# A change to a kernel

A Trainium2 kernel in Tile. Each change is traced through the code before it is run; then its result is given, and at the end why.

## The inputs

From the reference program:

~~~python
D_MODEL = 1024
BATCH = 1
SEQ = 1024
DEPTH = 2
DEC_BATCH = 8
DEC_SEQ = 8
PAST_LEN = 512
PAGE_SIZE = 128
N_META = 16
N_A_LAYERS = DEPTH // 2
N_B_LAYERS = DEPTH - N_A_LAYERS
H_A = 8
DK_A = D_MODEL // (2 * H_A)
DV_A = D_MODEL // H_A
CHUNK_A = 64
GATE_CAP = 15.0
H_B = 16
DH_B = D_MODEL // H_B
Q_BLOCK = 128
D_FF = -(-8 * D_MODEL // (3 * 256)) * 256
EPS = 1e-6
kernel_name = 'fox_mlstm_yoco_step'
_drawn_inputs = setup_inputs
def setup_inputs(seed: int = 0) -> dict:
    key = jax.random.key(seed)
    ks = jax.random.split(key, 32)
    f32 = jnp.float32
    n_pages = PAST_LEN // PAGE_SIZE
    n_phys = (DEC_BATCH * n_pages * 5) // 4
    HK, HV, HD = H_A * DK_A, H_A * DV_A, H_B * DH_B
    def nrm(k, shape, scale=1.0):
        return jax.random.normal(k, shape, f32) * scale
    def gain(k, shape):
        return 1.0 + 0.05 * jax.random.normal(k, shape, f32)
    page_table = jax.random.permutation(ks[8], n_phys)[:DEC_BATCH * n_pages].reshape(DEC_BATCH, n_pages).astype(jnp.int32)
    return {
        'x_prompt': nrm(ks[0], (BATCH, SEQ, D_MODEL)),
        'x_sample': nrm(ks[1], (DEC_BATCH, DEC_SEQ, D_MODEL)),
        'state_C': nrm(ks[2], (N_A_LAYERS, DEC_BATCH, H_A, DK_A, DV_A), 0.5),
        'state_n': nrm(ks[3], (N_A_LAYERS, DEC_BATCH, H_A, DK_A), 0.5),
        'state_m': nrm(ks[4], (N_A_LAYERS, DEC_BATCH, H_A)),
        'cache_k': nrm(ks[5], (n_phys, PAGE_SIZE, H_B, DH_B)),
        'cache_v': nrm(ks[6], (n_phys, PAGE_SIZE, H_B, DH_B)),
        'cache_logf': jax.nn.log_sigmoid(3.0 + nrm(ks[7], (n_phys, PAGE_SIZE, H_B))),
        'page_table': page_table,
        'meta_tokens': nrm(ks[9], (N_META, D_MODEL)),
        'norm_a': gain(ks[10], (N_A_LAYERS, D_MODEL)),
        'w_in_a': nrm(ks[11], (N_A_LAYERS, D_MODEL, 2 * HK + 2 * HV + 2 * H_A), D_MODEL ** -0.5),
        'b_ig_a': nrm(ks[12], (N_A_LAYERS, H_A), 0.5),
        'b_fg_a': 3.0 + nrm(ks[13], (N_A_LAYERS, H_A), 0.5),
        'mh_norm_a': gain(ks[14], (N_A_LAYERS, H_A, DV_A)),
        'w_out_a': nrm(ks[15], (N_A_LAYERS, HV, D_MODEL), HV ** -0.5),
        'norm_kv': gain(ks[16], (D_MODEL,)),
        'w_kvf': nrm(ks[17], (D_MODEL, 2 * HD + H_B), D_MODEL ** -0.5),
        'b_fg_b': 3.0 + nrm(ks[18], (H_B,), 0.5),
        'k_norm_b': gain(ks[19], (DH_B,)),
        'norm_b': gain(ks[20], (N_B_LAYERS, D_MODEL)),
        'w_qo_b': nrm(ks[21], (N_B_LAYERS, D_MODEL, HD + D_MODEL), D_MODEL ** -0.5),
        'q_norm_b': gain(ks[22], (N_B_LAYERS, DH_B)),
        'w_out_b': nrm(ks[23], (N_B_LAYERS, HD, D_MODEL), HD ** -0.5),
        'norm_ffn': gain(ks[24], (DEPTH, D_MODEL)),
        'w_gate_up': nrm(ks[25], (DEPTH, D_MODEL, 2 * D_FF), D_MODEL ** -0.5),
        'w_down': nrm(ks[26], (DEPTH, D_FF, D_MODEL), D_FF ** -0.5),
        'norm_final': gain(ks[27], (D_MODEL,)),
    }
def setup_inputs(seed=0):
    import zlib
    import numpy as np
    out = dict(_drawn_inputs(seed))
    spreads = {}
    factors = {'cache_logf': 2.945, 'norm_b': 8.0, 'q_norm_b': 8.0}
    for name, (base, spread) in spreads.items():
        noise = np.random.default_rng([zlib.crc32(name.encode()), seed]).standard_normal(out[name].shape)
        drawn = base * np.exp(spread * noise) if base else spread * noise
        out[name] = __import__('jax').numpy.asarray(drawn.astype(out[name].dtype))
    for name, factor in factors.items():
        out[name] = (out[name] * factor).astype(out[name].dtype)
    return out
~~~

## The kernel

This version passes the check below. Parts that the changes do not touch are left out, as marked.

~~~python
from contextlib import ExitStack
import concourse.bass as bass
import concourse.tile as tile
from concourse import mybir
from concourse.masks import make_identity
F32 = mybir.dt.float32
F32R = mybir.dt.float32r
I32 = mybir.dt.int32
AF = mybir.ActivationFunctionType
ALU = mybir.AluOpType
AX = mybir.AxisListType
PSUM = bass.MemoryType.PSUM
DRAM = bass.MemoryType.DRAM
P = 128
D = 1024
KT = D // P
NB, NQ = 8, 8
NS = NB * NQ
NM = 16
SEQ = 1024
T0 = NS + NM
T = T0 + SEQ
NP = NM + SEQ
TT = [(0, T0)] + [(T0 + P * i, T0 + P * (i + 1)) for i in range(SEQ // P)]
NT = len(TT)
GRP = [(0, 1, 2), (3, 4, 5), (6, 7, 8)]
TS = [(TT[g[0]][0], TT[g[-1]][1]) for g in GRP]
SL = max(b - a for a, b in TS)
HA, DK, DV = 8, 64, 128
HB, DH = 16, 64
DFF = 2816
NF = DFF // P
PAGE, NPG = 128, 4
PAST = PAGE * NPG
EPS = 1e-6
CAP = 15.0
# ... lines 37 to 42 stand in the diff
        self.n = 0
    def pool(self, name, bufs=1, **kw):
        if kw.get("space") is not DRAM:
            kw.setdefault("reuse_waits", "tile")
        return self.tc.tile_pool(name=name, bufs=bufs, **kw)
    def uid(self, s):
        self.n += 1
        return f"{s}_{self.n}"
    def mm3(self, ps, sh, sl, mh, ml, first, last):
        mm = self.nc.tensor.matmul
        mm(ps, sh, mh, start=first, stop=False)
        mm(ps, sh, ml, start=False, stop=False)
        mm(ps, sl, mh, start=False, stop=last)
    def consts(self):
        nc, I = self.nc, self.I
        c = self.ctx.enter_context(self.pool("const"))
        self.dram = self.ctx.enter_context(self.tc.tile_pool(name="scr", bufs=1, space=DRAM))
# ... lines 60 to 62 left out
        self.ones = c.tile([P, P], F32, name="ones")
        nc.vector.memset(self.ones, 1.0)
        self.eps = c.tile([P, 1], F32, name="eps")
        nc.vector.memset(self.eps, EPS)
        self.gain = c.tile([P, NG], F32, name="gain")
# ... lines 68 to 70 left out
        with self.pool("g0") as gp, self.pool("g0p", space=PSUM) as pp:
            rows = gp.tile([NG, P], F32, name="grows")
            for at, src, n in (
                (G_A, I["norm_a"][0], 8), (G_F, I["norm_ffn"].rearrange("l d -> (l d)"), 16),
                (G_KV, I["norm_kv"], 8), (G_B, I["norm_b"][0], 8), (G_FIN, I["norm_final"], 8),
                (G_MH, I["mh_norm_a"][0].rearrange("h d -> (h d)"), 8),
            ):
                nc.scalar.dma_start(rows[at : at + n, :], src.rearrange("(k p) -> k p", p=P))
            ps = pp.tile([P, NG], F32, name="gps")
            nc.tensor.transpose(ps, rows, self.ident[:NG, :NG])
            nc.vector.tensor_copy(self.gain, ps)
    def wpools(self, ctx, raw, split, **side):
        self.wp = ctx.enter_context(self.pool(self.uid("wpool"), **(side or {"side": "right"})))
        self.wbufs = (raw, split)
    def load_w(self, pieces, g=None, nk=KT, keep=None):
        nc = self.nc
        n = sum(p.shape[1] for p in pieces)
        new = lambda pool, nm, dt, bufs: pool.tile([P, max(nk * n, self.wmin)], dt, name=self.uid(nm), tag=nm, bufs=bufs)[
            :, : nk * n].rearrange("p (k n) -> p k n", k=nk)
        if self.slots:
            x = self.slot
            cut = lambda t: t[:, : nk * n].rearrange("p (k n) -> p k n", k=nk)
            raw = cut(self.slots[x % 2])
            self.slot += 1
        else:
            raw = new(self.wp, "wraw", F32, self.wbufs[0])
        if self.slots and not keep:
            hi, lo = (cut(self.slots[y]) for y in (2 + x % 4, 6 + x % 4))
        else:
            pool, bufs = (keep, 1) if keep else (self.wp, self.wbufs[1])
            hi, lo = (new(pool, nm, F32R, bufs) for nm in ("whi", "wlo"))
        o = 0
        for p in pieces:
            w = p.shape[1]
            nc.sync.dma_start(raw[:, :, o : o + w], p.rearrange("(k p) n -> p k n", p=P))
            o += w
        if g is None:
            self.split(raw, hi, lo)
        else:
            for k in range(nk):
                gk = self.gain[:, g + k : g + k + 1]
                nc.scalar.activation(hi[:, k], raw[:, k], AF.Copy, scale=gk)
                nc.vector.scalar_tensor_tensor(out=lo[:, k], in0=raw[:, k], scalar=gk, in1=hi[:, k].bitcast(F32),
                                               op0=ALU.mult, op1=ALU.subtract)
        return hi, lo
    def split(self, src, hi, lo):
        self.nc.scalar.copy(hi, src)
        self.nc.vector.tensor_tensor(out=lo, in0=src, in1=hi.bitcast(F32), op=ALU.subtract)
    def log_sigmoid(self, pool, x, shape, tag):
# ... lines 120 to 128 left out
        nc.vector.tensor_scalar(out=w, in0=q, scalar1=2.0 / 17, scalar2=2.0 / 15, op0=ALU.mult, op1=ALU.add)
        for k in (13, 11, 9, 7, 5, 3, 1):
            nc.vector.tensor_tensor(out=w, in0=w, in1=q, op=ALU.mult)
            nc.vector.tensor_scalar(out=w, in0=w, scalar1=2.0 / k, scalar2=None, op0=ALU.add)
        nc.vector.tensor_tensor(out=w, in0=w, in1=z, op=ALU.mult)
        nc.vector.scalar_tensor_tensor(out=x, in0=x, scalar=0.0, in1=w, op0=ALU.min, op1=ALU.subtract)
    def new_x(self, t):
        n = TS[t][1] - TS[t][0]
        self.X[t] = tuple(
            self.xp.tile([P, KT, n], F32R, name=self.uid(f"x{t}{s}"), tag=f"x{t}{s}") for s in "hl"
        )
        return self.X[t]
    def x_tile(self, i, k):
        t = i // 3
        o = TS[t][0]
        a, b = TT[i][0] - o, TT[i][1] - o
        xh, xl = self.X[t]
        return xh[:, k, a:b], xl[:, k, a:b]
    def fm_cols(self, ps, wh, wl, t):
        xh, xl = self.X[t]
        for k in range(KT):
            self.mm3(ps, wh[:, k, :], wl[:, k, :], xh[:, k, :], xl[:, k, :], k == 0, k == KT - 1)
    def tm_proj(self, pieces, g, pp, tag, bufs, evac, then=None):
        n = sum(p.shape[1] for p in pieces)
        halves = [
            self.load_w([p[z * 512 : (z + 1) * 512] for p in pieces], None if g is None else g + 4 * z, nk=4)
            for z in range(2)
        ]
        for i, (t0, t1) in enumerate(TT):
            m = t1 - t0
            ps = pp.tile([P, 512], F32, name=self.uid("tmps"), tag=tag, bufs=bufs)
            for k in range(KT):
                wh, wl = halves[k // 4]
                xh, xl = self.x_tile(i, k)
                self.mm3(ps[:m, :n], xh, xl, wh[:, k % 4, :], wl[:, k % 4, :], k == 0, k == KT - 1)
            evac(i, m, ps)
            if then and i % 3 == 2:
                then(i // 3)
    def add_sq(self, H, t, m, sp, x):
        nc = self.nc
        t0, t1 = TS[t]
        n = t1 - t0
        if x == 0:
            self.sums[t] = sp.tile([P, SL], F32, name=self.uid("ns"), tag="ns", bufs=2)
            nc.scalar.activation(self.sums[t][:, :n], H[t][:, m], AF.Square)
            return
        sq = sp.tile([P, SL], F32, name=self.uid("nq"), tag="nq", bufs=2)[:, :n]
# ... lines 176 to 182 stand in the diff
        ps = pp.tile([P, 512], F32, name=self.uid("nps"), tag="n")
        nc.tensor.matmul(ps[:, :n], self.ones, self.sums[t][:, :n], start=True, stop=True)
        r = sp.tile([P, SL], F32, name=self.uid("nr"), tag="nr")[:, :n]
        nc.scalar.activation(r, ps[:, :n], AF.Sqrt, scale=1.0 / D, bias=self.eps)
        for i in GRP[t]:
            yield
            rs = r[:, TT[i][0] - t0 : TT[i][1] - t0]
            nc.vector.reciprocal(rs, rs)
# ... lines 191 to 197 stand in the diff
                for k in range(2):
                    nc.vector.scalar_tensor_tensor(
                        out=y[:, k], in0=H[t][:, 2 * z + k], scalar=self.gain[:, g + 2 * z + k : g + 2 * z + k + 1],
                        in1=r, op0=ALU.mult, op1=ALU.mult)
# ... lines 202 to 207 stand in the diff
        self.hD = self.dram.tile([P, KT, T], F32, name="hD")
        self.X = {}
        self.wmin = 0
        self.slots = None
        cy, cb = ExitStack(), ExitStack()
        with ExitStack() as c1:
            self.xp = c1.enter_context(self.pool("x"))
            with ExitStack() as c2:
                vp = c2.enter_context(self.pool("vH"))
                vt = [vp.tile([P, 3 * HA * (DV + 1)], F32, name=f"vA{t}") for t in range(3)]
                heads = self.phase_a(vt)
                H = [v[:, : KT * (t1 - t0)].rearrange("p (k n) -> p k n", k=KT) for v, (t0, t1) in zip(vt, TS)]
                self.mlp(H, I["w_out_a"][0], 0, heads, cb)
            ys = cy.enter_context(self.pool("yS")).tile([P, KT, T0], F32, name="yS")
            self.phase_b(ys, cy.enter_context(self.pool("wg7")), cb)
            self.attend_prompt(ys)
            cy.close()
            hp = c1.enter_context(self.pool("H"))
            H = [hp.tile([P, KT, t1 - t0], F32, name=f"Ht{t}") for t, (t0, t1) in enumerate(TS)]
            self.mlp(H, I["w_out_b"][0], 1)
    def mlp(self, H, w, l, heads=None, cb=None):
        nc = self.nc
# ... lines 230 to 235 stand in the diff
            wp = cw.enter_context(self.pool(self.uid("slots"), side="right"))
            self.slot = 0
            slots = {x: wp.tile([P, max(self.wmin, KT * P)], F32 if x < 2 else F32R, name=self.uid("slot"))
                     for x in (range(10) if cb else (*range(2, 10), 0, 1))}
            with ExitStack() as c:
                gp = c.enter_context(self.pool(self.uid("gh")))
                wp = c.enter_context(self.pool(self.uid("wo")))
                pp = c.enter_context(self.pool(self.uid("po"), bufs=3, space=PSUM))
                load = lambda e, t: e.dma_start(H[t], self.hD[:, :, TS[t][0] : TS[t][1]])
                ws = []
                for m in range(KT):
                    cut = lambda a: a[:, : KT * P].rearrange("p (k n) -> p k n", k=KT)
                    if cb:
                        raw = wp.tile([P, KT, P], F32, name=self.uid("woraw"), tag="raw", bufs=1) if m < 4 else cut(slots[m % 2])
                    else:
                        raw = cut(slots[1 - m % 2])
                    nc.sync.dma_start(raw, w[:, m * P : (m + 1) * P].rearrange("(k p) n -> p k n", p=P))
                    if (m < 4) == bool(cb):
                        both = wp.tile([P, 2, KT, P], F32R, name=self.uid("wo2"), tag="both", bufs=4)
                        ws.append((both[:, 0], both[:, 1]))
                    else:
                        ws.append((cut(slots[2 + m % 4]), cut(slots[6 + m % 4])))
                    self.split(raw, *ws[m])
                    t = m // 3
                    if m in (1, 4, 7) and (t == 0 or not heads):
                        load(nc.gpsimd if heads else nc.sync, t)
                def unit(t, m, x):
                    n = TS[t][1] - TS[t][0]
                    ps = pp.tile([P, 512], F32, name=self.uid("pops"), tag="po")
# ... lines 265 to 271 stand in the diff
                    for x in range(3):
                        unit(0, x, x)
                        for _ in range(2):
                            gate(1)
                    while gate(1):
                        pass
                    load(nc.gpsimd, 1)
                    H2 = [2]
                    for t, m in ((0, 3), (1, 0), (1, 1), (0, 4), (1, 2), (0, 5), (1, 3), (0, 6), (1, 4), (0, 7), (1, 5),
                                 (1, 6), (1, 7)):
                        unit(t, m, m)
                        if not gate(2) and H2:
                            load(nc.gpsimd, H2.pop())
                    run = (x for t in range(2) for x in norm(t))
                else:
                    for m in range(KT):
                        unit(0, m, m)
                    run = norm(0)
                    for m in range(KT):
                        unit(1, m, m)
                        next(run, None)
# ... lines 293 to 318 stand in the diff
        return f
    return deco
@_add(Net)
def load_x(self):
    nc, I = self.nc, self.I
    with self.pool("lx", bufs=2) as lp, self.pool("lxp", bufs=2, space=PSUM) as pp:
        gr = lp.tile([P, D], F32, name="gr", bufs=1)
        nc.scalar.dma_start(gr, I["norm_a"][0].partition_broadcast(P))
        for i, (t0, t1) in enumerate(TT):
            n = t1 - t0
            if i % 3 == 0:
                self.new_x(i // 3)
            xin = lp.tile([P, D], F32, name="xin", bufs=3)
# ... lines 332 to 336 left out
            xn = lp.tile([P, D], F32, name="xn")
            r = lp.tile([P, 2], F32, name="r0")
            nc.scalar.activation(xn[:n], xin[:n], AF.Square, accum_out=r[:n, 0:1])
            nc.scalar.activation(r[:n, 1:2], r[:n, 0:1], AF.Sqrt, scale=1.0 / D, bias=self.eps[:n])
            nc.vector.reciprocal(r[:n, 1:2], r[:n, 1:2])
            nc.vector.scalar_tensor_tensor(out=xn[:n], in0=xin[:n], scalar=r[:n, 1:2], in1=gr[:n], op0=ALU.mult,
                                           op1=ALU.mult)
            hs = lp.tile([P, KT, P], F32, name="hs")
            for g in range(2):
                ks = slice(4 * g, 4 * g + 4)
# ... lines 347 to 350 left out
                o = t0 - TS[i // 3][0]
                xh, xl = self.X[i // 3]
                self.split(ps[:, :, :n], xh[:, ks, o : o + n], xl[:, ks, o : o + n])
# ... lines 354 to 357 left out
                (nc.scalar.copy if g else nc.vector.tensor_copy)(hs[:, ks, :n], ps[:, :, :n])
            nc.gpsimd.dma_start(self.hD[:, :, t0:t1], hs[:, :, :n])
@_add(Net)
def phase_a(self, vt):
    nc, I, O = self.nc, self.I, self.O
    w_in = I["w_in_a"][0]
    qkD = self.dram.tile([8, P, T], F32, name="qkD")
    ogD = self.dram.tile([8, P, T], F32, name="ogD")
    v = lambda i: vt[i // 3][:, i % 3 * HA * (DV + 1) : (i % 3 + 1) * HA * (DV + 1)].rearrange(
        "p (h d) -> p h d", h=HA)
    with ExitStack() as c3:
# ... lines 369 to 373 left out
        self.fin = (tm, den, ssq)
# ... lines 375 to 381 left out
        with ExitStack() as cw, self.pool("ppA0", bufs=4, space=PSUM) as pp:
            self.wpools(cw, 3, 4)
            self.load_x()
            for c in (3, 0, 1, 2):
                c0 = 2 * HA * DK + 256 * c
# ... lines 387 to 392 left out
        pp = c3.enter_context(self.pool("ppA", bufs=2, space=PSUM))
        self.wpools(c3, 2, 3, side="left")
        self.cache_prep()
        def qk_out():
            for m in range(8):
                wh, wl = self.load_w([w_in[:, m * P : (m + 1) * P]])
# ... lines 399 to 413 left out
        def gates_out():
            get = lambda m: self.load_w([w_in[:, (16 + m) * P : (17 + m) * P]])
            ws = [get(0)]
            for m in range(8):
                wh, wl = ws[m]
                for t, (t0, t1) in enumerate(TS):
                    n = t1 - t0
                    ps = pp.tile([P, 512], F32, name=self.uid("mmA"), tag="mmA")
                    xh, xl = self.X[t]
# ... lines 423 to 432 left out
        def heads(gp, pp, tag="gh", op=None):
            ready = []
            todo = [(t, h) for t in (0, 1, 2) for h in left[t]]
            def ahead():
# ... lines 437 to 454 left out
    nc, I = self.nc, self.I
# ... lines 456 to 468 left out
        on = sp.tile([P, PAST], F32, name="cso")
        ps = pp.tile([P, 512], F32, name="csps")
        for n in range(NPG):
            nc.tensor.transpose(ps[:, n * P : n * P + P], lp[:, n].rearrange("p b h -> p (b h)"), self.ident)
        nc.scalar.activation(lt, ps, AF.Copy, scale=-1.0)
# ... lines 474 to 480 left out
    nc, I, O = self.nc, self.I, self.O
    tm, den, ssq = self.fin
    if True:
        bias = kp.tile([P, 16], F32, name="gbias")
# ... lines 485 to 593 left out
    nc, I, O = self.nc, self.I, self.O
# ... lines 595 to 597 left out
        for _ in range(n):
# ... lines 599 to 606 left out
        load = lambda i: self.chunk_load(i, sets[i % 3], *args)
# ... lines 608 to 663 left out
    ps = pp.tile([P, P], F32, name="nnp", tag="cps")
# ... lines 665 to 671 left out
def chunk_load(self, i, rp, pp, kp, C, v, qkD, eD, wD, tm, eb=None):
    nc = self.nc
    t0, t1 = TT[i]
# ... lines 675 to 685 left out
    return dict(qk=qk, eb=eb, qw=qw, kw=kw)
@_add(Net)
def first_load(self, R, sp):
    nc, I = self.nc, self.I
# ... lines 690 to 703 left out
    ps = pp.tile([P, 512], F32, name="n0p", tag="sps")
# ... lines 705 to 753 left out
        ps = pp.tile([P, 2, DV + 1], F32, name=f"cp{i}{z}", tag="cps")
# ... lines 755 to 766 left out
def chunk_out(self, i, R, rp, pp, kp, C, v, qkD, eD, wD, tm, den, ssq, f, sp=None, exp=None):
# ... lines 768 to 770 left out
    at, qw = R["eb"], R["qw"]
    W = 96
    nps = []
    def done(ps, g, hs):
        hx = slice(hs[0], hs[0] + 3, 2)
        nc.vector.tensor_copy(den[:L, i, hx], ps[:L, :, DV])
        if i == 0:
            y = R["y"][g]
            nc.scalar.copy(y[:L], ps[:L, :, :DV])
            nps.append((y, hx))
        else:
            nc.scalar.copy(v(i)[:L, hx, :DV], ps[:L, :, :DV])
    new = lambda g: pp.tile([P, 2, DV + 1], F32, name=f"nps{i}{g}", tag="nps")
# ... lines 784 to 856 left out
    ps = pp.tile([P, P], F32, name="nnp", tag="cps")
# ... lines 858 to 864 left out
def norm_heads(self, t, v, rp):
    nc = self.nc
    tm, den, ssq = self.fin
    g = slice(3 * t, 3 * t + 3)
    rd = rp.tile([P, 3, HA], F32, name=f"rd{t}", tag="rd", bufs=1)
    f = rp.tile([P, 3, HA], F32, name=f"fA{t}", tag="fA", bufs=1)
    nc.vector.scalar_tensor_tensor(out=rd, in0=den[:, g], scalar=-1.0, in1=den[:, g], op0=ALU.mult, op1=ALU.max)
    nc.vector.tensor_tensor(out=rd, in0=rd, in1=tm[:, g, 32:40], op=ALU.max)
    nc.vector.reciprocal(rd, rd)
    nc.vector.tensor_tensor(out=f, in0=ssq[:, g], in1=rd, op=ALU.mult)
    nc.vector.tensor_tensor(out=f, in0=f, in1=rd, op=ALU.mult)
    nc.scalar.activation(f, f, AF.Sqrt, scale=1.0 / DV, bias=self.eps)
    yield
    nc.vector.reciprocal(f, f)
    nc.vector.tensor_tensor(out=f, in0=f, in1=rd, op=ALU.mult)
    for x, i in enumerate(GRP[t]):
        L = TT[i][1] - TT[i][0]
        nc.vector.tensor_tensor(
            out=v(i)[:L, :, :DV], in0=v(i)[:L, :, :DV], in1=f[:L, x, :].unsqueeze(2).broadcast_to([L, HA, DV]),
            op=ALU.mult)
        yield
@_add(Net)
def gate_head(self, t, h, v, og, gp, pp, tag):
    nc = self.nc
    yh, yl = self.X[t] if h else self.new_x(t)
    g0, g1 = TS[t]
    n = g1 - g0
    ps = pp.tile([P, 512], F32, name=self.uid("ghps"), tag=tag)
    for i in GRP[t]:
        t0, t1 = TT[i]
        nc.tensor.transpose(ps[:, t0 - g0 : t1 - g0], v(i)[: t1 - t0, h, :DV], self.ident[: t1 - t0, : t1 - t0])
    y = gp.tile([P, SL], F32, name=self.uid("yg"), tag="yg", bufs=3)
    nc.vector.scalar_tensor_tensor(out=y[:, :n], in0=ps[:, :n], scalar=self.gain[:, G_MH + h : G_MH + h + 1],
# ... lines 898 to 974 stand in the diff
    self.nc.scalar.dma_start(g, self.I["norm_final"].partition_broadcast(P))
    return g
@_add(Net)
def final(self, H, t, gr, sp, pools):
    nc, O = self.nc, self.O
    pp, pn = pools
    s0 = TS[t][0]
    ss = pn.tile([P, 512], F32, name=self.uid("fss"), tag="n")
    r = sp.tile([P, 3], F32, name=self.uid("fr"), tag="fr", bufs=2)
    nc.vector.memset(r, 1.0)
    tiles = [(x, i, TT[i][0], TT[i][1]) for x, i in enumerate(GRP[t])]
    turned = []
# ... lines 987 to 994 stand in the diff
            if (x, g) == (0, 1):
                for y, _, a, b in tiles:
                    nc.tensor.matmul(ss[: b - a, y : y + 1], self.sums[t][:, a - s0 : b - s0], self.ones[:, 0:1],
                                     start=True, stop=True)
                    nc.scalar.activation(r[: b - a, y : y + 1], ss[: b - a, y : y + 1], AF.Sqrt, scale=1.0 / D,
                                         bias=self.eps[: b - a])
                nc.vector.reciprocal(r, r)
            if x == 0 and g == 0:
                continue
            for xx, gg in (((0, 0), (0, 1)) if x == 0 else ((x, g),)):
# ... lines 1005 to 1017 stand in the diff
    self.value_scratch()
# ... lines 1019 to 1028 stand in the diff
                self.mm3(ps[:m, :256], xh, xl, wh[:, k % 4, :], wl[:, k % 4, :], k == 0, k == KT - 1)
            nc.scalar.copy(vs[:m, x], ps[:m, :256])
            for _ in norm:
                pass
        self.value_rows(vs, 3 * t, slice(0, 256))
@_add(Net)
def value_scratch(self):
    scr = lambda n, s: self.dram.tile(s, F32, name=n)
    self.vD = scr("vD", [NP, D])
    self.vsD = scr("vsD", [NS, D])
@_add(Net)
def value_rows(self, t, i0, cs):
    O = self.O
    n = t.shape[1]
    flat = lambda a: a.rearrange("t h d -> t (h d)")
    for po, so in ((flat(O["p_v"][0]), flat(O["s_v"].rearrange("b t h d -> (b t) h d"))), (self.vD, self.vsD)):
# ... lines 1045 to 1051 left out
def phase_b(self, ys, w7, cb):
    nc, I, O = self.nc, self.I, self.O
    wkv, wqo = I["w_kvf"], I["w_qo_b"][0]
    scr = lambda n, s: self.dram.tile(s, F32, name=n)
    self.kD, self.qD = ([scr(n + z, [8, P, NP]) for z in "hl"] for n in ("kD", "qD"))
    self.kS, self.qS = (scr(n, [8, P, T0]) for n in ("kS", "qS"))
    self.og2D = scr("og2D", [8, P, T])
# ... lines 1059 to 1062 left out
    with self.pool("fb", bufs=2) as fp, self.pool("fbp", bufs=2, space=PSUM) as pp:
        gn = fp.tile([P, DH], F32, name="gk", bufs=1)
        nc.scalar.dma_start(gn, I["k_norm_b"].partition_broadcast(P))
        gc = fp.tile([P, 2], F32, name="gqk", bufs=1)
# ... lines 1067 to 1070 left out
        lf = fp.tile([P, NT, HB], F32, name="lfB", bufs=1)
# ... lines 1072 to 1076 left out
        flat = lambda a: a.rearrange("t h d -> t (h d)")
        for c in (3, 1, 2):
            vs = fp.tile([P, NT, 256], F32, name=f"vst{c}", tag="vst")
# ... lines 1080 to 1093 left out
        for w, g, gi, dst, dstS in ((wkv, G_KV, 0, self.kD, self.kS), (wqo, G_B, 1, self.qD, self.qS)):
            gcol = gc[:, gi : gi + 1]
            for c in range(4):
                raw = fp.tile([P, NT, 256], F32, name=self.uid("raw"), tag="raw")
                nc.gpsimd.memset(raw[NS:, 0, :], 0.0)
                ss = fp.tile([P, NT, 4], F32, name=self.uid("ss"), tag="ss")
# ... lines 1100 to 1106 left out
                def turn(q, v4, c=c, raw=raw, gi=gi, gcol=gcol, dst=dst, dstS=dstS):
                    for hp in range(2):
# ... lines 1109 to 1116 left out
                        hi = fp.tile([P, SL], F32R, name=self.uid("bhi"), tag="bhi")
                        lo = fp.tile([P, SL], F32R, name=self.uid("blo"), tag="blo")
# ... lines 1119 to 1148 left out
        ps = pp.tile([P, 512], F32, name="og0ps", tag="b", bufs=4)
# ... lines 1150 to 1154 left out
    with self.pool("spp") as sp, self.pool("sp2", bufs=2) as s2, self.pool("gb", bufs=3) as fp, \
            self.pool("spps", bufs=2, space=PSUM) as pp:
        def gates():
            for m in range(7):
                if m == 4:
                    self.w7 = gate(7, keep=w7)
                wh, wl = gate(m) if m else w0
# ... lines 1162 to 1179 left out
    self.slots = None
@_add(Net)
def forget(self, lf):
    nc, I, O = self.nc, self.I, self.O
# ... lines 1184 to 1200 left out
        on = fp.tile([HB, NP], F32, name="onB")
# ... lines 1202 to 1205 left out
        ps = pp.tile([P, 8, HB], F32, name="fgcq", tag="fg")
# ... lines 1207 to 1210 left out
def softmax_rows(self, pool, s, n, mx, cq, tag, bufs=3, divide=True):
# ... lines 1212 to 1223 left out
    nc, I, O = self.nc, self.I, self.O
# ... lines 1225 to 1228 left out
    on = sp.tile([P, NQ], F32, name="cson")
# ... lines 1230 to 1290 left out
    nc, I, O = self.nc, self.I, self.O
# ... lines 1292 to 1301 left out
        for _ in range(n):
            next(fill, None)
    def load(b):
        if b:
            self.load_page(sk, b)
        nck = s2.tile([P, PAST], F32, name=f"nck{b}", tag="nck")
        (nc.sync if b else nc.scalar).dma_start(nck, self.csE[b])
        vp = []
        for n in range(NPG):
            p = s2.tile([P, D], F32, name=f"vp{b}{n}", tag="vp", bufs=6)
            nc.sync.dma_start(p, I["cache_v"][bass.DynSlice(self.pages[b * NPG + n], 1)].rearrange(
                "a p h d -> (a p) (h d)"))
            vp.append(p)
        Q = qb[b % 2]
        for z in range(2):
            r = slice(z * 64, z * 64 + 64)
            for u in range(2):
                c = (2 * u + z) * NQ
                nc.vector.tensor_copy(Q[r, u::2, c : c + NQ], qt[r, u::2, b * NQ : (b + 1) * NQ])
        rows[b] = dict(kp=self.page.pop(b), vp=vp, nck=nck, Q=Q)
# ... lines 1322 to 1332 left out
            R["ps"] = pp.tile([P, PAST], F32, name=f"sps{b}", tag="s", bufs=1)
        for u in range(2):
            for c in range(4):
                nc.tensor.matmul(R["ps"][32 * c : 32 * c + 32, n * PAGE : (n + 1) * PAGE], R["Q"][:, 2 * c + u, :],
                                 R["kT", n][:, 2 * c + u, :], start=(u == 0), stop=(u == 1))
# ... lines 1338 to 1340 left out
        pn = R["pn"] = pp.tile([P, 512], F32, name=f"spn{b}", tag="sn", bufs=1)
# ... lines 1342 to 1346 left out
        nc.vector.tensor_tensor_reduce(out=s[:, :PAST], in0=R["ps"], in1=R["nck"], scale=1.0, scalar=NEG, op0=ALU.add,
                                       op1=ALU.max, accum_out=mx[:, 0:1])
# ... lines 1349 to 1353 left out
        s, pn = R["s"], R["pn"]
        pt = R["pt"] = s2.tile([P, 5, P], F32, name=f"ptS{b}", tag="ptS", bufs=1)
        ps = pp.tile([P, 4, P], F32, name=f"ptp{b}", tag="kt")
# ... lines 1357 to 1361 left out
    def product(b):
        R = rows[b]
        pt = R["pt"]
        po = R["po"] = pp.tile([P, 512], F32, name=f"po{b}", tag="po", bufs=1)
        for n in range(NPG + 1):
            for c in range(4):
                src, m = (R["vp"][n], P) if n < NPG else (vn, NS)
                nc.tensor.matmul(po[32 * c : 32 * c + 32, :256], pt[:m, n, 32 * c : 32 * c + 32],
                                 src[:, 256 * c : 256 * c + 256], start=(n == 0), stop=(n == NPG))
        od = s2.tile([P, 4, DH], F32, name=f"od{b}", tag="od", bufs=1)
        nc.vector.scalar_tensor_tensor(out=od, in0=po[:, :256].rearrange("p (x d) -> p x d", x=4), scalar=R["r"],
                                       in1=dm, op0=ALU.mult, op1=ALU.mult)
        o1 = R["o1"] = s2.tile([P, DH], F32, name=f"o1{b}", tag="o1", bufs=1)
        nc.vector.tensor_reduce(out=o1, in_=od.rearrange("p x d -> p d x"), op=ALU.add, axis=AX.X)
# ... lines 1376 to 1429 left out
        nm = sp.tile([P, NM], F32, name=f"nm{g}")
# ... lines 1431 to 1442 left out
        pn = pp.tile([P, 512], F32, name=f"mps{g}", tag="sn", bufs=1)
# ... lines 1444 to 1462 left out
    for _ in fill:
# ... lines 1464 to 1500 left out
        def place_k(hp, nm=None):
# ... lines 1502 to 1528 left out
        first, firstc, firsts = {}, {}, {}
# ... lines 1530 to 1532 left out
        first[1], firstc[1] = place_k(1), place_c(1)
# ... lines 1534 to 1541 left out
        first[0] = [place_k(0, "qh")]
# ... lines 1543 to 1577 left out
                    ps = [pp.tile([P, 512], F32, name=f"sp{hp}_{qb}_{c}_{z}", tag="sp", bufs=3) for z in range(2)]
# ... lines 1579 to 1759 left out
    arrays, I, O = {}, {}, {}
# ... lines 1761 to 1763 left out
        I[name] = nc.dram_tensor(f"in_{name}", a.shape, _mybir.dt.from_np(a.dtype), kind="ExternalInput").ap()
# ... lines 1765 to 1770 left out
~~~

## The check

Each version is built for the chip and then run in the instruction-level simulator with its race detector on. The run must end, and the outputs must be finite and agree with the reference within bounds. A version can fail by a data race, a semaphore race, a deadlock, NaN or inf, wrong values, a read of memory that it has not written, or a refusal by the build. The simulator fills memory that was never written with NaN and refuses most reads of bytes that still belong to an earlier tile. Tile gives a tile its slot at its first write; tiles of one tag take their slots in the order in which the code first writes them, while other ready work may be reordered; a deadlock over slots is found when the kernel is built.

## Change 1, to the kernel above

~~~diff
--- before.py
+++ after.py
@@ -37,6 +37,33 @@
 NEG = -1.0e30
 G_A, G_F, G_KV, G_B, G_FIN, G_MH = 0, 8, 24, 32, 40, 48
 NG = 56
+class PairWeights:
+    def __init__(self, net, w, slots, H):
+        self.net, self.w = net, w
+        cut = lambda t, a=0: t[:, a : a + KT * P].rearrange("p (k n) -> p k n", k=KT)
+        flat = [h.rearrange("p k n -> p (k n)") for h in H]
+        self.raw = [(cut(slots[0]), cut(slots[1])), (cut(flat[0]), cut(flat[0], KT * P)),
+                    (cut(flat[2], 4 * SL), cut(flat[1], 2 * KT * P))]
+        self.both = [(cut(slots[2 + i]), cut(slots[6 + i])) for i in range(4)]
+    def load(self, x):
+        c0 = x % 2 * DFF + x // 2 * 2 * P
+        for i, r in enumerate(self.raw[x % 3]):
+            self.net.nc.sync.dma_start(r, self.w[:, c0 + i * P : c0 + i * P + P].rearrange("(k p) n -> p k n", p=P))
+    def split(self, x, i):
+        self.net.split(self.raw[x % 3][i], *self.both[i])
+    def sums(self, x):
+        r1, r2 = self.raw[x % 3]
+        (a11, a12), (a21, a22) = ((r[:, :4], r[:, 4:]) for r in (r1, r2))
+        tt = self.net.nc.gpsimd.tensor_tensor
+        tt(out=a22, in0=a21, in1=a22, op=ALU.add)
+        tt(out=a21, in0=a11, in1=a21, op=ALU.subtract)
+        tt(out=a11, in0=a22, in1=a11, op=ALU.subtract)
+        tt(out=a12, in0=a12, in1=a11, op=ALU.subtract)
+    def split_sums(self, x):
+        for i in range(2):
+            self.net.split(self.raw[x % 3][i], *self.both[2 + i])
+    def parts(self, x):
+        return self.both[:2], self.both[2:]
 class Net:
     def __init__(self, ctx, tc, I, O):
         self.ctx, self.tc, self.nc, self.I, self.O = ctx, tc, tc.nc, I, O
@@ -176,7 +203,7 @@
         nc.scalar.activation(sq, H[t][:, m], AF.Square)
         s = self.sums[t][:, :n]
         (nc.vector if x == KT - 1 else nc.gpsimd).tensor_tensor(out=s, in0=s, in1=sq, op=ALU.add)
-    def norm_x(self, H, t, g, sp, pp):
+    def norm_x(self, H, t, g, sp, pp, inplace=False):
         nc = self.nc
         t0, t1 = TS[t]
         n = t1 - t0
@@ -191,7 +218,7 @@
         xh, xl = self.new_x(t)
         for z in range(4):
             ks = slice(2 * z, 2 * z + 2)
-            y = sp.tile([P, 2, SL], F32, name=self.uid("ny"), tag="ny", bufs=3)[:, :, :n]
+            y = H[t][:, ks] if inplace else self.ny(self.uid("ny"))[:, :, :n]
             if g is None:
                 nc.vector.tensor_tensor(out=y, in0=H[t][:, ks], in1=r.unsqueeze(1).broadcast_to([P, 2, n]), op=ALU.mult)
             else:
@@ -202,6 +229,41 @@
             nc.scalar.copy(xh[:, ks, :], y)
             yield
             nc.vector.tensor_tensor(out=xl[:, ks, :], in0=y, in1=xh[:, ks, :].bitcast(F32), op=ALU.subtract)
+    def norm_two(self, H, g, sp, pp, Tx):
+        nc = self.nc
+        y1, y2 = H[1], H[2]
+        ps = pp.tile([P, 512], F32, name=self.uid("nps"), tag="n")
+        nc.tensor.matmul(ps[:, :SL], self.ones, self.sums[2], start=True, stop=True)
+        r = sp.tile([P, SL], F32, name=self.uid("nr"), tag="nr")
+        nc.scalar.activation(r, ps[:, :SL], AF.Sqrt, scale=1.0 / D, bias=self.eps)
+        for x in range(3):
+            yield
+            nc.vector.reciprocal(r[:, x * P : x * P + P], r[:, x * P : x * P + P])
+        xh, xl = self.new_x(2)
+        lo, hi = slice(0, 4), slice(4, 8)
+        for k in range(KT):
+            nc.vector.scalar_tensor_tensor(out=y2[:, k], in0=y2[:, k], scalar=self.gain[:, g + k : g + k + 1], in1=r,
+                                           op0=ALU.mult, op1=ALU.mult)
+        yield
+        sub = lambda e, o, a, b: e.tensor_tensor(out=o, in0=a, in1=b, op=ALU.subtract)
+        sub(nc.vector, y1[:, lo], y2[:, lo], y1[:, lo])
+        t2 = []
+        for z in range(2):
+            t = self.ny(self.uid("t2"))
+            sub(nc.vector, t, y2[:, 4 + 2 * z : 6 + 2 * z], y1[:, 2 * z : 2 * z + 2])
+            self.split(t, *(y[:, 2 * z : 2 * z + 2] for y in Tx[2]))
+            t2.append(t)
+        yield
+        for z in range(2):
+            ks = slice(2 * z, 2 * z + 2)
+            sub(nc.gpsimd, y2[:, ks], y2[:, 4 + 2 * z : 6 + 2 * z], y2[:, ks])
+            self.split(y2[:, ks], xh[:, ks], xl[:, ks])
+        self.split(y1[:, lo], *Tx[1])
+        for z in range(2):
+            ks = slice(4 + 2 * z, 6 + 2 * z)
+            sub(nc.gpsimd, y1[:, ks], y1[:, ks], t2[z])
+            self.split(y1[:, ks], *(y[:, 2 * z : 2 * z + 2] for y in Tx[4]))
+        self.split(y2[:, hi], xh[:, hi], xl[:, hi])
     def run(self):
         nc, tc, I, O, ctx = self.nc, self.tc, self.I, self.O, self.ctx
         self.consts()
@@ -230,6 +292,7 @@
         self.sums = {}
         with self.pool(self.uid("nsp")) as sp, self.pool(self.uid("npp"), bufs=2, space=PSUM) as pn, \
                 self.tc.manual_schedule(engines={mybir.EngineType.PE}):
+            self.ny = lambda nm: sp.tile([P, 2, SL], F32, name=nm, tag="ny", bufs=3)
             if cb:
                 self.wmin = 4 * 272
             cw = cb or ExitStack()
@@ -265,7 +328,11 @@
                     self.fm_cols(ps[:, :n], *ws[m], t)
                     nc.vector.tensor_tensor(out=H[t][:, m], in0=H[t][:, m], in1=ps[:, :n], op=ALU.add)
                     self.add_sq(H, t, m, sp, x)
-                norm = lambda t: self.norm_x(H, t, G_F + 8 * l, sp, pn)
+                    if t == 2:
+                        nc.gpsimd.dma_start(self.hD[:, m, TS[t][0] : TS[t][1]], H[t][:, m])
+                    elif x == KT - 1:
+                        nc.gpsimd.dma_start(self.hD[:, :, TS[t][0] : TS[t][1]], H[t])
+                norm = lambda t: self.norm_x(H, t, G_F + 8 * l, sp, pn, inplace=t == 1)
                 if heads:
                     gate = heads(gp, c.enter_context(self.pool("ghp", bufs=2, space=PSUM)), "gh",
                                  lambda n: sp.tile([P, 2, SL], F32, name=n, tag="ny", bufs=3)[:, 0])
@@ -293,26 +360,32 @@
                     for _ in run:
                         pass
                     run = norm(1)
-                first = []
+                weights = PairWeights(self, self.I["w_gate_up"][l], slots, H)
                 for x, m in enumerate((4, 5, 6, 7, 0, 1, 2, 3) if cb else range(KT)):
                     unit(2, m, x)
                     for _ in range(2):
                         next(run, None)
-                    if x in (3, 5):
-                        self.slots = slots
-                        first.append(self.load_w([self.I["w_gate_up"][l][:, (x == 5) * DFF : (x == 5) * DFF + P]]))
+                    if x == 3:
+                        weights.load(0)
+                    elif x == 5:
+                        weights.split(0, 0)
+                        weights.split(0, 1)
+                        weights.sums(0)
                 for _ in run:
                     pass
+                weights.split_sums(0)
+                self.slots = slots
             with cw if not cb else ExitStack():
                 each = lambda t, m: self.add_sq(H, t, m, sp, m)
+                begin = lambda Tx: self.norm_two(H, G_F + 8 * l, sp, pn, Tx)
                 if cb:
                     def after(t):
                         nc.gpsimd.dma_start(self.hD[:, :, TS[t][0] : TS[t][1]], H[t])
                         return self.norm_x(H, t, None, sp, pn)
-                    self.ffn(H, l, first, norm(2), each, after, self.first_values)
+                    self.ffn(H, l, weights, begin, each, after, self.first_values)
                 else:
                     fin = self.final_setup(sp)
-                    self.ffn(H, l, first, norm(2), each, None, lambda fp, pp, last: self.final(H, last, fin, sp, (pp, pn)))
+                    self.ffn(H, l, weights, begin, each, None, lambda fp, pp, last: self.final(H, last, fin, sp, (pp, pn)))
 def _add(cls):
     def deco(f):
         setattr(cls, f.__name__, f)
@@ -898,77 +971,161 @@
                                    in1=og[:, :n], op0=ALU.mult, op1=ALU.mult)
     self.split(y[:, :n], yh[:, h, :], yl[:, h, :])
 @_add(Net)
-def ffn(self, H, l, first, begin, each, after, end):
+def ffn(self, H, l, weights, begin, each, after, end):
     nc, I = self.nc, self.I
-    wg, wd = I["w_gate_up"][l], I["w_down"][l]
-    CH = 2
-    with self.pool(f"ffn{l}", bufs=2) as fp, self.pool(f"ffnp{l}", bufs=3, space=PSUM) as pp:
-        acts = {}
-        def gate_up(f):
-            ah = fp.tile([P, T], F32R, name=f"ah{l}_{f}", tag="ah", bufs=4)
-            al = fp.tile([P, T], F32R, name=f"al{l}_{f}", tag="al", bufs=4)
-            ss = {}
-            w = dict(enumerate(first)) if f == 0 else {}
-            order = [(u, t) for u in range(2) for t in range(3)]
-            if f == 0:
-                order = [(0, 0), (0, 1), (1, 0), (1, 1), (0, 2), (1, 2)]
-            for x, (u, t) in enumerate(order):
-                for _ in range(3 if f == 0 and x in (1, 2) else 99 if f == 0 and x == 3 else 0):
-                    next(begin, None)
-                if u not in w:
-                    c0 = u * DFF + f * P
-                    w[u] = self.load_w([wg[:, c0 : c0 + P]])
-                t0, t1 = TS[t]
-                n = t1 - t0
-                ps = pp.tile([P, 512], F32, name=self.uid("fps"), tag="f")
-                self.fm_cols(ps[:, :n], *w[u], t)
+    wd = I["w_down"][l]
+    size = [b - a for a, b in TS]
+    flat = [h.rearrange("p k n -> p (k n)") for h in H]
+    hT = [self.dram.tile([P, NF, n], F32, name=f"hT{l}_{t}") for t, n in enumerate(size)]
+    with self.pool(f"ffn{l}") as fp, self.pool(f"ffnp{l}", space=PSUM) as pp:
+        Tx = {x: tuple(fp.tile([P, 4, SL], F32R, name=f"T{l}_{x}{s}") for s in "hl") for x in (2, 1, 4)}
+        fs = [fp.tile([P, SL], F32, name=f"fs{l}_{x}") for x in range(3)]
+        fs += [flat[0][:, 2048 : 2048 + SL]] + [flat[2][:, a : a + SL] for a in (0, SL, 2 * SL, 3 * SL, 2560)]
+        fs += [flat[1][:, a * SL : a * SL + SL] for a in range(5)]
+        turn = [0]
+        def place():
+            turn[0] += 1
+            return fs[(turn[0] - 1) % len(fs)]
+        begin = begin(Tx)
+        bank = lambda nm, tag: pp.tile([P, 512], F32, name=self.uid(nm), tag=tag, bufs=2 if tag == "f" else 4)
+        def product(ps, w, x, first):
+            mm = nc.tensor.matmul
+            for k in range(4):
+                for i, (a, b) in enumerate(((0, 0), (0, 1), (1, 0))):
+                    mm(ps, w[a][:, k], x[b][:, k], start=first and k == i == 0, stop=k == 3 and i == 2,
+                       skip_group_check=True)
+        keep = {}
+        def unit(x, hooks):
+            u, f = x % 2, x // 2 * 2
+            a, s = weights.parts(x)
+            half = lambda w, z: tuple(y[:, 4 * z : 4 * z + 4] for y in w)
+            add = lambda o, i, j: nc.vector.tensor_tensor(out=o, in0=i, in1=j, op=ALU.add)
+            def done(t, i, o, src):
+                n = size[t]
                 if u == 0:
-                    s = fp.tile([P, SL], F32, name=self.uid("fs"), tag="fs", bufs=4)
-                    nc.scalar.activation(s[:, :n], ps[:, :n], AF.Silu)
-                    ss[t] = s
+                    nc.scalar.activation(o[:, :n], src[:, :n], AF.Silu)
+                    keep[t, i] = o
                 else:
-                    s = ss[t]
-                    nc.vector.tensor_tensor(out=s[:, :n], in0=ps[:, :n], in1=s[:, :n], op=ALU.mult)
-                    self.split(s[:, :n], ah[:, t0:t1], al[:, t0:t1])
-            acts[f] = (ah, al)
-        def down(c0, c1):
-            last = c1 - c0 > 1
-            hv = [[self.load_w([wd[c * CH * P : (c + 1) * CH * P, z * 512 : z * 512 + 512]], nk=CH)
-                   for c in range(c0, c1)] for z in range(2)]
-            nk = CH * (c1 - c0)
-            steps = iter(())
-            for z0 in ((None,) if last else (0, 1)):
-                for t, (t0, t1) in enumerate(TS):
-                    for m in (range(8) if last else range(4 * z0, 4 * z0 + 4)):
-                        ms = slice((m % 4) * P, (m % 4) * P + P)
-                        ps = pp.tile([P, 512], F32, name=self.uid("dps"), tag="d")
-                        o = ps[:, : t1 - t0]
-                        for k in range(nk):
-                            wh, wl = hv[m // 4][k // CH]
-                            ah, al = acts[c0 * CH + k]
-                            self.mm3(o, wh[:, k % CH, ms], wl[:, k % CH, ms], ah[:, t0:t1], al[:, t0:t1], k == 0,
-                                     k == nk - 1)
-                        nc.vector.tensor_tensor(out=H[t][:, m], in0=H[t][:, m], in1=o, op=ALU.add)
-                        if last:
-                            each(t, m)
-                            next(steps, None)
-                            if after is None and t and m == 1:
-                                end(fp, pp, t - 1)
-                    if last and after is None:
-                        if t == 2:
-                            end(fp, pp, t)
-                    elif last:
-                        for _ in steps:
-                            pass
-                        steps = after(t)
-            if last and after:
-                end(fp, pp, steps)
-        NC = NF // CH
-        for f in range(NF):
-            gate_up(f)
-            if f >= CH and f % CH == 0 and f // CH < NC - 1:
-                down(f // CH - 1, f // CH)
-        down(NC - 2, NC)
+                    nc.vector.tensor_tensor(out=o[:, :n], in0=src[:, :n], in1=keep[t, i][:, :n], op=ALU.mult)
+                    nc.sync.dma_start(hT[t][:, f + i], o[:, :n])
+            def whole(i):
+                ps = bank("fps", "f")
+                self.fm_cols(ps[:, : size[0]], *a[i], 0)
+                done(0, i, place() if u == 0 else keep[0, i], ps)
+            b = {}
+            v = {}
+            def m1():
+                b[1] = bank("m1", "d")[:, :SL]
+                product(b[1], half(a[0], 0), half(self.X[1], 0), True)
+                v["c"] = place()
+                nc.scalar.copy(v["c"], b[1])
+            def m2():
+                product(b[1], half(a[0], 1), half(self.X[1], 1), False)
+                done(1, 0, place() if u == 0 else keep[1, 0], b[1])
+            def m6():
+                b[2] = bank("m6", "d")[:, :SL]
+                product(b[2], half(s[0], 0), Tx[2], True)
+                add(v["c"], v["c"], b[2])
+            def m7():
+                b[3] = bank("m7", "d")[:, :SL]
+                product(b[3], half(s[1], 0), half(self.X[2], 0), True)
+                v["u"] = place()
+                add(v["u"], v["c"], b[3])
+            def m5():
+                b[4] = bank("m5", "d")[:, :SL]
+                product(b[4], half(s[1], 1), Tx[1], True)
+                add(v["u"], v["u"], b[4])
+                done(2, 1, v["u"], v["u"])
+            def m4():
+                product(b[3], half(a[1], 1), Tx[4], False)
+                o = place()
+                add(o, v["c"], b[3])
+                done(1, 1, o, o)
+            def m3():
+                product(b[4], half(s[0], 1), half(self.X[2], 1), False)
+                add(v["c"], v["c"], b[4])
+                done(2, 0, v["c"], v["c"])
+            steps = [lambda: whole(0), lambda: whole(1), m1, m6, m2, m7, m5, m4, m3]
+            if x == 0:
+                steps = [steps[y] for y in (0, 2, 1, 4, 3, 5, 6, 7, 8)]
+            for y, g in enumerate(steps):
+                g()
+                for h in hooks.get(y, ()):
+                    h()
+        cut = lambda ts, n: [tuple(y[:, i * 2 * SL : i * 2 * SL + 2 * SL] for y in ts) for i in range(n)]
+        spl = lambda t: [y.rearrange("p k n -> p (k n)") for y in t]
+        def places():
+            xt = [self.X[t] for t in range(3)]
+            x0, x1, x2 = (cut(spl(xt[t]), n) for t, n in ((0, 3), (1, 4), (2, 4)))
+            a = [y for x in (2, 1, 4) for y in cut(spl(Tx[x]), 2)] + x2
+            return [x0 + x1 + a[:4], a[4:] + x1 + a[:1], a[1:] + a[:1] + a[1:2]], a[2]
+        NC = NF // 2
+        seq = [(t, z, c) for t in range(3) for z in range(2)
+               for c in ((*range(1, NC), 0) if (t, z) == (2, 1) else range(NC))]
+        where = []
+        wpart, hpart = {}, {}
+        def fetch(i):
+            if i >= len(seq):
+                return
+            t, z, c = seq[i]
+            if not where:
+                where.extend(places())
+            if z == 0 or (t, c) == (2, 0):
+                n = size[t]
+                r = self.ny(f"hr{l}_{i}").rearrange("p k n -> p (k n)")[:, : 2 * n].rearrange("p (k n) -> p k n", k=2)
+                nc.gpsimd.dma_start(r, hT[t][:, 2 * c : 2 * c + 2])
+                y = where[1] if z else where[0][t][c]
+                hpart[t, c] = tuple(p[:, : 2 * n].rearrange("p (k n) -> p k n", k=2) for p in y)
+                self.split(r, *hpart[t, c])
+            wpart[i] = self.load_w([wd[2 * c * P : 2 * c * P + 2 * P, 512 * z : 512 * z + 512]], nk=2)
+        ahead = 2
+        for x in range(NF):
+            hooks = {}
+            if x == 0:
+                weights.load(1)
+                hooks = {0: [lambda: [next(begin, None) for _ in range(3)]], 1: [lambda: list(begin)],
+                         2: [lambda: weights.load(2)]}
+            elif x + 2 < NF:
+                weights.load(x + 2)
+            if x + 1 < NF:
+                hooks.setdefault(4, []).append(lambda x=x: weights.split(x + 1, 0))
+                hooks.setdefault(7, []).extend([lambda x=x: weights.split(x + 1, 1), lambda x=x: weights.sums(x + 1)])
+                hooks.setdefault(8, []).append(lambda x=x: weights.split_sums(x + 1))
+            else:
+                hooks = {4: [lambda: fetch(0)], 7: [lambda: fetch(1)]}
+                self.slot = 0
+            unit(x, hooks)
+        for t in range(3):
+            nc.gpsimd.dma_start(H[t], self.hD[:, :, TS[t][0] : TS[t][1]])
+        steps = iter(())
+        acc = {}
+        for i, (t, z, c) in enumerate(seq):
+            fetch(i + ahead)
+            n = size[t]
+            lead, last = i % NC == 0, i % NC == NC - 1
+            wh, wl = wpart.pop(i)
+            ah, al = hpart[t, c]
+            for m in range(4):
+                if lead:
+                    acc[m] = bank("dps", "d")
+                o = acc[m][:, :n]
+                ms = slice(m * P, m * P + P)
+                for k in range(2):
+                    self.mm3(o, wh[:, k, ms], wl[:, k, ms], ah[:, k], al[:, k], lead and k == 0, last and k == 1)
+                if last:
+                    nc.vector.tensor_tensor(out=H[t][:, 4 * z + m], in0=H[t][:, 4 * z + m], in1=o, op=ALU.add)
+                    each(t, 4 * z + m)
+            if z == 0:
+                next(steps, None)
+            if last and z == 1:
+                for _ in steps:
+                    pass
+                steps = after(t) if after else end(fp, pp, t)
+        if after:
+            end(fp, pp, steps)
+        else:
+            for _ in steps:
+                pass
 @_add(Net)
 def final_setup(self, sp):
     g = sp.tile([P, D], F32, name="gfin")
@@ -987,8 +1144,8 @@
     for x, i, t0, t1 in tiles:
         L = t1 - t0
         for g in range(2):
-            ps = (pn.tile([P, 512], F32, name=self.uid("fin"), tag="n") if (x, g) == (1, 1) else
-                  pp.tile([P, 512], F32, name=self.uid("fin"), tag="f"))
+            d = t == 2 and x
+            ps = pp.tile([P, 512], F32, name=self.uid("fin"), tag="d" if d else "f", bufs=4 if d else 2)
             for k in range(4):
                 nc.tensor.transpose(ps[:L, k * P : k * P + P], H[t][:, 4 * g + k, t0 - s0 : t1 - s0], self.ident)
             turned.append(ps)
@@ -1005,13 +1162,14 @@
                 _, ii, a, b = tiles[xx]
                 L = b - a
                 gs = slice(gg * 512, gg * 512 + 512)
-                o = sp.tile([P, 2, SL], F32, name=self.uid("ny"), tag="ny", bufs=3).rearrange("p k t -> p (k t)")[:, :512]
+                o = self.ny(self.uid("ny")).rearrange("p k t -> p (k t)")[:, :512]
                 nc.vector.scalar_tensor_tensor(out=o[:L], in0=turned[2 * xx + gg][:L], scalar=r[:L, xx : xx + 1],
                                                in1=gr[:L, gs], op0=ALU.mult, op1=ALU.mult)
                 if ii == 0:
                     nc.sync.dma_start(O["y_sample"].rearrange("b t d -> (b t) d")[:, gs], o[:NS])
                 else:
                     nc.sync.dma_start(O["y_prompt"][0, (ii - 1) * P : ii * P, gs], o)
+        yield
 @_add(Net)
 def first_values(self, fp, pp, norm):
     nc = self.nc
@@ -1019,10 +1177,10 @@
     w = self.I["w_kvf"]
     halves = [self.load_w([w[z * 512 : (z + 1) * 512, D : D + 256]], G_KV + 4 * z, nk=4) for z in range(2)]
     for t in range(3):
-        vs = fp.tile([P, T], F32, name=f"vf{t}", tag="ah", bufs=4)[:, :768].rearrange("p (i d) -> p i d", i=3)
+        vs = self.ny(f"vf{t}").rearrange("p k t -> p (k t)").rearrange("p (i d) -> p i d", i=3)
         for x, i in enumerate(GRP[t]):
             m = TT[i][1] - TT[i][0]
-            ps = pp.tile([P, 512], F32, name=self.uid("tmps"), tag="f")
+            ps = pp.tile([P, 512], F32, name=self.uid("tmps"), tag="f", bufs=2)
             for k in range(KT):
                 wh, wl = halves[k // 4]
                 xh, xl = self.x_tile(i, k)
~~~

### Trace

1. The diff, hunk by hunk.
- `PairWeights`: raw weight pairs in `slots[0]`, `slots[1]`, in `H[0]`, and in parts of `H[2]` and `H[1]`. Split pairs go in slots 2..9. Four sums run on gpsimd in place.
- `norm_x`: `inplace` writes the result over `H[t]`; otherwise tag `ny`.
- `norm_two`: normalizes group 2 in `H[2]`, forms block differences in `H[1]`, `H[2]` and two `ny` tiles, and fills `Tx` and `X[2]`.
- `mlp`: defines `self.ny`, saves `H` to `hD` after `unit`, norms group 1 in place, and preloads pair 0.
- `ffn`: gate/up by a seven-product scheme, hidden values to DRAM `hT`, then a down pass from `hT`. PSUM tags `f` (2) and `d` (4).
- `final`: becomes a generator; tag `d` for late tiles of group 2.
- `first_values`: staging moves from `ah` to `ny`.

2. Sizes. `TS` is (0,336), (336,720), (720,1104), so `SL` = 384. The old `ffn` pool held 8×4416 + 4×1536 = 41472 bytes. The new one holds six `Tx` tiles of 4·384·4 = 6144, i.e. 36864, plus 3×1536 = 4608: 41472 again. PSUM is 2 + 4 banks plus the two of `npp`, which is 8, as the Trainium skill counts banks per partition under PSUM.

3. Is the algebra right? With A11, A12 the k-halves of column block 0, and A21, A22 those of block 1, `sums` gives a22 = A21+A22 = S1, a21 = A11−A21 = S3, a11 = S1−A11 = S2, a12 = A12−S2 = S4. Each line reads only operands still holding the needed value. So `s[0]` is (S2, S4) and `s[1]` is (S3, S1).

4. `norm_two`: `y1[:, lo]` = B12−B11 = T1, `t` = B22−T1 = T2, `y2[:, ks]` = B22−B12 = T3, `y1[:, hi]` = B21−T2 = −T4. `X[2]` is (T3, B22). `m1` gives A11·B11, copied into `c` before `m2` adds A12·B21: C11. `m6` makes c = U2. `m7` makes u = U2+M7, and `m5` makes u = U2+M7+M5 = C22. `m4` adds A22·(−T4) to M7's bank, so o = U2+M7−M4 = C21. `m3` adds S4·B22 to M5's bank, so c = U2+M5+M3 = C12. The calls `done(2,1)`, `done(1,1)`, `done(2,0)` match (token group, block).

5. Does accumulation survive the reads in between? `start=first and k == i == 0` is false for `m2`, `m4`, `m3`. Those banks got a start in `m1`, `m7`, `m5` over the same 384 columns, and no other start hits those banks meanwhile, since each `d` tile owns a bank. By the Trainium skill's PSUM page the bits stay set after the last-matmul flag, and a synchronised read midway is allowed. Tile orders the read before the next write.

6. Is group 1's `H` normalized when `norm_two` reads it? `inplace=t == 1` writes it there, and `for _ in run: pass` completes before `ffn`. The raw residual was saved earlier: `elif x == KT - 1` fires at (0,7) and (1,7), after all eight m, and group 2 is saved per m. The later in-place writes are ordered behind these DMA reads as accesses to the same tile.

7. Overlap of scratch in `H`. `flat[0]` has 2688 columns: raw 0..2048, `fs` 2048..2432. `flat[2]` raw is 1536..2560, `fs` 0..1536 and 2560..2944. `flat[1]` raw is 2048..3072, `fs` 0..1920. All disjoint. `load(1)` overwrites `H[0]` after `norm(0)` ended. `load(2)` is hook 2, after `list(begin)` at hook 1, so the differences are read first. The first place in `flat[2]`, `fs[4]`, is taken by x=0's `m7`, also after `begin`.

8. Scratch rotation: a gate unit takes 6 places and an up unit 3, nine per pair out of 14. Pair p's values live at most through its up unit, and the sixth place of the next pair is the first to come round again. The outgoing `hT` DMA is a tracked reader.

9. Weight rotation. `load(x+2)` writes `raw[(x+2)%3]`, last used by x−1, whose `split_sums` ran at hook 8 of unit x−2. `split(x+1,0)` at hook 4 replaces `a[0]`, whose last use is `m2` (y=4, or y=3 for x=0). `split(x+1,1)` follows `m4` at 7. `split_sums` follows `m3` at 8. First trip: slots 2,6 and 3,7 are split at position 5 of group 2. The output weights there (m=4,5 with `cb`, m=0,1 without) were consumed at positions 0 and 1. Last trip: x=19 loads 21, x=20 loads none, and column 2560+256 = 2816 stays within `DFF`.

10. Does `fetch` overwrite live data during unit 21? `fetch(0)` at hook 4 uses `slots[0]`, 2, 6 and `X[0]`. 21%3 = 0, but its raw sums were split in unit 20, `a[0]` ended at `m2`, and `X[0]` ended at y=1. `fetch(1)` at hook 7 uses `slots[1]`, 3, 7 after `m4`. `fetch(2)` comes after the unit.

11. Hidden places: X pieces are 768 wide, and 3·768 = 2304 ≤ 2688. Group 0 takes x0, x1, a0..a3 (11). Group 1 takes a4..a9, x1, a0, with a4 fetched at index 20 while group 0 still holds only its own pieces. Group 2 takes a1..a9, a0, a1. The second a1 (c=10) is fetched at index 52, after c=0 was used at 44. `(2, 1)` runs c=1..10 then 0, refetched at 63 into a2, whose c=1 was used at 55. Lead and last stay at i%11 = 0 and 10.

12. New X tiles: `after(0)` steps during group 1 and replaces `X[0]`, whose pieces only group 0 used. `after(1)` replaces `X[1]` during group 2, which does not use x1. `after(2)` runs after all products. No stale handle is touched later.

13. `H` is reloaded from `hD` after the units and before the first down addition. The four `d` banks of one half are evacuated at its last c before the next lead needs them.

14. Could `first_values` block on `ny`? One `vs` is live while `norm_x` cycles four `ny` tiles through three slots. Two slots remain for these; and were the third needed, `vs` finishes through group 0 matmuls that need only `X[0]`, so no cycle forms. 2·384 = 768 fits three rows of 256.

15. `final`: x=0 holds two `f` banks, evacuated together at g=1. For t=2 the later tiles use `d`, free after the last evacuation. `for _ in steps` drains every generator. The gpsimd operands are all SBUF, and each vector instruction has at most one PSUM tensor.

16. No fault was found. The riskiest access is the reuse of X and Tx pieces as hidden storage, closed by `return [x0 + x1 + a[:4], a[4:] + x1 + a[:1], a[1:] + a[:1] + a[1:2]], a[2]` with the reordered last half. What remains is a rounding increase from the differences, against bounds that are not printed, and how the builder treats `skip_group_check`. The forecast is a pass.

Verdict before the run: it passes the check (chance of passing: 80 in 100).

### Result

The version passed the check. It also gave the right result on a Trainium2 chip.

## Why change 1 passed

A near version deadlocked:

~~~text
DeadlockException: Deadlock detected!
Tile x2h_435_5772 (needed by I-5805, InstTensorCopy from kernel.py::144) is waiting for a slot of tag 'x2h' of pool 'x' (bufs=1); all of that tag's slots are held by x2h_355_4966.
If the tiles on a line above must be live at the same time, raise bufs= for their tag or give some of them another tag.
  line 1926, in kernel: with tile.TileContext(nc) as tc:
~~~

From that version to this one:

~~~diff
--- before.py
+++ after.py
@@ -1013,14 +1013,13 @@
                 self.fm_cols(ps[:, : size[0]], *a[i], 0)
                 done(0, i, place() if u == 0 else keep[0, i], ps)
-            x1, x2 = self.X[1], self.X[2]
             b = {}
             v = {}
             def m1():
                 b[1] = bank("m1", "d")[:, :SL]
-                product(b[1], half(a[0], 0), half(x1, 0), True)
+                product(b[1], half(a[0], 0), half(self.X[1], 0), True)
                 v["c"] = place()
                 nc.scalar.copy(v["c"], b[1])
             def m2():
-                product(b[1], half(a[0], 1), half(x1, 1), False)
+                product(b[1], half(a[0], 1), half(self.X[1], 1), False)
                 done(1, 0, place() if u == 0 else keep[1, 0], b[1])
             def m6():
@@ -1030,5 +1029,5 @@
             def m7():
                 b[3] = bank("m7", "d")[:, :SL]
-                product(b[3], half(s[1], 0), half(x2, 0), True)
+                product(b[3], half(s[1], 0), half(self.X[2], 0), True)
                 v["u"] = place()
                 add(v["u"], v["c"], b[3])
@@ -1044,5 +1043,5 @@
                 done(1, 1, o, o)
             def m3():
-                product(b[4], half(s[0], 1), half(x2, 1), False)
+                product(b[4], half(s[0], 1), half(self.X[2], 1), False)
                 add(v["c"], v["c"], b[4])
                 done(2, 0, v["c"], v["c"])
~~~

The easiest place to break is unit 0. It starts before group 2's normalized input exists: hook 1, `list(begin)`, runs `norm_two`, whose `xh, xl = self.new_x(2)` replaces `self.X[2]`. In this version `half(self.X[2], 0)` in `m7` and `half(self.X[2], 1)` in `m3` look the tile up when called, after hook 1, and get the new one.

The near version bound `x1, x2 = self.X[1], self.X[2]` at the start of `unit`, so its unit 0 still read the old `X[2]` in `m7` and `m3`. The message fits: x2h_435_5772 waits for the single `x2h` slot, held by x2h_355_4966.

The message does not print the ring; the code supplies a likely one. The split of `y2[:, ks]` into the new tile waits for the old tile's last reader, `m3`. `m3` writes `b[4]`, after `add(v["u"], v["u"], b[4])` has read it. That add needs `m7`'s `v["u"]`, the fifth place, `fs[4]`, which is `flat[2]` columns 0 to 384; writing it must follow the split's read of `y2`. `X[1]` is not replaced during unit 0, so capturing it was harmless.

The deciding rule, that a one-slot tag's new tile needs the old one's release, is in the message.

The trace in hindsight. Steps 4 and 7 come nearest: step 7 sets `list(begin)` at hook 1 before the later products, and step 4 takes `m7` and `m3` to read the new `X[2]`. Neither asks when the handle is looked up, although `self.X[2]` evaluated inside `m7` and `m3` is what avoids the deadlock; step 12 treats stale handles only for `after`. Recounts hold: 41472 bytes, 14 places, nine per pair, indices 20, 44, 52, 55 and 63. Step 16's open doubts, rounding against unprinted bounds and `skip_group_check`, are settled for this check by the pass, and the chip run also gave the right result.

To carry over. Where a callback run midway through a unit replaces a tile held in a one-slot tag, check whether each later product looks its handle up before or after that replacement, and follow the old tile's last reader back for a ring through reused scratch and PSUM.
